# A change to a kernel

A Trainium2 kernel in raw Bass for eight cores. Each change is traced through the code before it is run; then its result is given, and at the end why.

## The inputs

From the reference program:

~~~python
D_MODEL = 1024
BATCH = 8
SEQ = 2048
DEPTH = 1
DEC_BATCH = 128
DEC_SEQ = 8
PAST_LEN = 2048
PAGE_SIZE = 128
HEAD_DIM = 64
H_FOX = 8
H_DIFF = 4
V_DIFF = 2 * HEAD_DIM
W_FOX = H_FOX * HEAD_DIM
W_DIFF_QK = H_DIFF * 2 * HEAD_DIM
W_DIFF_V = H_DIFF * V_DIFF
D_FF = -(-8 * D_MODEL // (3 * 256)) * 256
Q_BLOCK = 128
ALPHA = (2 * DEPTH) ** 0.25
BETA = (8 * DEPTH) ** -0.25
LN_EPS = 1e-5
NEG_INF = -1e30
FORGET_BIAS_INIT = 3.0
COL_SPLITS = (W_FOX, W_FOX, W_FOX, H_FOX, W_DIFF_QK, W_DIFF_QK, W_DIFF_V, D_MODEL, D_MODEL)
D_IN = sum(COL_SPLITS)
def setup_inputs(seed: int = 0) -> dict:
    key = jax.random.key(seed)
    ks = jax.random.split(key, 40)
    n_pages = PAST_LEN // PAGE_SIZE
    n_used = DEC_BATCH * n_pages
    n_phys = (5 * n_used) // 4
    def nrm(k, shape, scale=1.0):
        return jax.random.normal(k, shape, jnp.float32) * scale
    page_table = jax.random.permutation(ks[0], n_phys)[:n_used].reshape(DEC_BATCH, n_pages).astype(jnp.int32)
    return {
        "x_prompt": nrm(ks[1], (BATCH, SEQ, D_MODEL)),
        "x_sample": nrm(ks[2], (DEC_BATCH, DEC_SEQ, D_MODEL)),
        "c_prompt": nrm(ks[3], (BATCH, D_MODEL)),
        "c_sample": nrm(ks[4], (DEC_BATCH, D_MODEL)),
        "cache_k_fox": nrm(ks[5], (DEPTH, n_phys, PAGE_SIZE, H_FOX, HEAD_DIM)),
        "cache_v_fox": nrm(ks[6], (DEPTH, n_phys, PAGE_SIZE, H_FOX, HEAD_DIM)),
        "cache_logf_fox": jax.nn.log_sigmoid(FORGET_BIAS_INIT + nrm(ks[7], (DEPTH, n_phys, PAGE_SIZE, H_FOX))),
        "cache_k_diff": nrm(ks[8], (DEPTH, n_phys, PAGE_SIZE, H_DIFF, 2, HEAD_DIM)),
        "cache_v_diff": nrm(ks[9], (DEPTH, n_phys, PAGE_SIZE, H_DIFF, V_DIFF)),
        "page_table": page_table,
        "w_ada": nrm(ks[10], (DEPTH, D_MODEL, 6 * D_MODEL), 0.5 * D_MODEL ** -0.5),
        "b_ada": nrm(ks[11], (DEPTH, 6 * D_MODEL), 0.01),
        "w_in": nrm(ks[12], (DEPTH, D_MODEL, D_IN), D_MODEL ** -0.5),
        "b_forget": FORGET_BIAS_INIT + nrm(ks[13], (DEPTH, H_FOX), 0.1),
        "lambda_q1": nrm(ks[14], (DEPTH, HEAD_DIM), 0.1),
        "lambda_k1": nrm(ks[15], (DEPTH, HEAD_DIM), 0.1),
        "lambda_q2": nrm(ks[16], (DEPTH, HEAD_DIM), 0.1),
        "lambda_k2": nrm(ks[17], (DEPTH, HEAD_DIM), 0.1),
        "subln_gain": 1.0 + nrm(ks[18], (DEPTH, V_DIFF), 0.02),
        "w_branch_a": nrm(ks[19], (DEPTH, W_FOX, D_MODEL), BETA * W_FOX ** -0.5),
        "w_branch_b": nrm(ks[20], (DEPTH, W_DIFF_V, D_MODEL), BETA * W_DIFF_V ** -0.5),
        "w_out": nrm(ks[21], (DEPTH, D_MODEL, D_MODEL), BETA * D_MODEL ** -0.5),
        "ln1_gain": 1.0 + nrm(ks[22], (DEPTH, D_MODEL), 0.02),
        "ln1_bias": nrm(ks[23], (DEPTH, D_MODEL), 0.02),
        "w_ffn_gate": nrm(ks[24], (DEPTH, D_MODEL, D_FF), BETA * D_MODEL ** -0.5),
        "w_ffn_up": nrm(ks[25], (DEPTH, D_MODEL, D_FF), BETA * D_MODEL ** -0.5),
        "w_ffn_down": nrm(ks[26], (DEPTH, D_FF, D_MODEL), BETA * D_FF ** -0.5),
        "ln2_gain": 1.0 + nrm(ks[27], (DEPTH, D_MODEL), 0.02),
        "ln2_bias": nrm(ks[28], (DEPTH, D_MODEL), 0.02),
    }
~~~

## The kernel

This version passes the check below. Parts that the changes do not touch are left out, as marked.

~~~python
from contextlib import ExitStack
import numpy as np
import concourse.bass as bass
import concourse.mybir as mybir
from concourse.bass_utils import run_bass_kernel_spmd
F32 = mybir.dt.float32
BF16 = mybir.dt.bfloat16
I32 = mybir.dt.int32
AF = mybir.ActivationFunctionType
ALU = mybir.AluOpType
AX = mybir.AxisListType
NCORES = 8
D = 1024
KC = 8
T = 2048
DFF = 2816
FC = 22
DIN = 5128
NR = 17
ALPHA = 2.0 ** 0.25
LN_EPS = 1e-5
# ... lines 22 to 26 left out
NW, NP = 5, 7
LAG = 3
# ... lines 29 to 68 stand in the diff
        self.sem = nc.alloc_semaphore(name)
        self.n = 0
        self.at = {}
        self.last = None
    def up(self, *event, by=1):
        self.n += by
        self.at[event] = self.n
        self.last = event
        return self.sem, by
    def alias(self, *event):
        self.at[event] = self.n
# ... lines 80 to 89 left out
    def wait_ge(self, count, *event):
        value = count.at[event]
        if value > self.passed.get(count, 0):
            self.passed[count] = value
            self.eng.wait_ge(count.sem, value)
# ... lines 95 to 110 left out
        self.scalar_tensor_tensor, self.reciprocal, self.reduce_sum = eng.scalar_tensor_tensor, eng.reciprocal, eng.reduce_sum
# ... lines 112 to 116 left out
def build_program(n_phys):
    nc = bass.Bass("TRN2", target_bir_lowering=False)
    def din(name, shape, dt=F32):
        return nc.dram_tensor(name, list(shape), dt, kind="ExternalInput").ap()
    def dout(name, shape, dt=F32):
        return nc.dram_tensor(name, list(shape), dt, kind="ExternalOutput").ap()
# ... lines 123 to 133 left out
    w_fg = din("w_fg", [D, DFF]); w_fu = din("w_fu", [D, DFF]); w_fd = din("w_fd", [DFF, D])
# ... lines 135 to 140 left out
    mod = nc.dram_tensor("mod", [NR, 4 * D], F32, kind="Internal").ap()
    zkeep = nc.dram_tensor("zkeep", [T, D], F32, kind="Internal").ap()
# ... lines 143 to 170 stand in the diff
            te = e + 1e-3 * (k + 1)
            WUSE += [(te, te, x) for x in item_blocks(n)]
# ... lines 173 to 175 left out
            elif n < 128:
# ... lines 177 to 181 left out
    ORDER = []
    for n, (use, free, x) in enumerate(WUSE):
        ORDER.append((max(use - WLEAD, WUSE[n - NW][1] if n >= NW else -1e6), 0, x))
    for n, (use, x) in enumerate(PUSE):
# ... lines 186 to 192 stand in the diff
    for x in ORDER:
        if x[0] not in ("keys", "vals", "WD"):
            WPLACE[x] = len(WPLACE)
    WLIST = list(WPLACE)
# ... lines 197 to 199 left out
    for ph in (P1F, P1D):
        for nm, b in ph:
# ... lines 202 to 209 left out
            if nm[0] == "V":
                for t in [] if s else range(16):
                    STAGE[(base, t)] = len(STAGE)
                if s or ph is P1F:
                    STAGE[(base, S)] = len(STAGE)
    STAGED = list(STAGE)
    GATED = [(f, c) for p in range(4) for c in range(4) for f in (2 * p, 2 * p + 1)]
    SWILIST = [(hf, f, c) for hf in range(2) for f in range(FC) for c in (2 * hf, 2 * hf + 1) + ((S,) if hf else ())]
# ... lines 218 to 224 stand in the diff
            return es.enter_context(nc.sbuf_tensor(name, list(shape), dt))
        ident_f = sb("ident_f", [128, 128]); ident_b = sb("ident_b", [128, 128], BF16)
# ... lines 227 to 233 left out
        small = sb("small", [128, 48]); stat = sb("stat", [128, 32]); bnst = sb("bnst", [128, 12])
# ... lines 235 to 259 left out
        mrow = [r1d[0:NR, 3072 + i * 256:3328 + i * 256] for i in range(2)]
# ... lines 261 to 285 left out
        oAB = r4[:, 6144:8192].rearrange("p (j d) -> p j d", d=512)
# ... lines 287 to 308 left out
        filled = Count(nc, "psum_filled")
        by_act = Count(nc, "written_by_act"); by_dve = Count(nc, "written_by_dve"); by_pool = Count(nc, "written_by_pool")
# ... lines 311 to 332 left out
        def pe_program(pe):
            held, turn, ring_now = {}, {"g": 0, "s": 0, "o": 0}, ["g"]
            def fill(ring, freed, *key):
                b = RINGS[ring][turn[ring] % len(RINGS[ring])]
                turn[ring] += 1
                if b in held:
                    pe.wait_ge(held[b][0], *held[b][1])
                held[b] = (freed, key)
                bank[key] = b
                return psum[b]
# ... lines 343 to 351 left out
            def w256(*x):
                return weights(*x)[:, :].rearrange("p (k n) -> p k n", n=256)
            def w512(*x):
                return weights(*x)[:, :].rearrange("p (k n) -> p k n", n=512)
            def accumulate(out, pairs):
                for i, (l, r) in enumerate(pairs):
                    ins = pe.matmul(out, lhsT=l, rhs=r, start=(i == 0), stop=(i == len(pairs) - 1))
                return ins
            def done(*x):
                filled.alias("done", *x)
            def score(u):
# ... lines 363 to 365 left out
                for j in range(4):
                    s = pslot(4 * u + j)
                    pe.wait_ge(k_got[s], 4 * u + j)
                    for blk in range(8):
# ... lines 370 to 377 stand in the diff
                pe.matmul(p_[:, 0:1], lhsT=accS[:, :], rhs=ones_f[:, 0:1], start=True, stop=True).then_inc(*filled.up("acc", b))
# ... lines 379 to 382 left out
            def values(u):
                b, pg = u // 4, u % 4
# ... lines 385 to 392 left out
                filled.alias("pv", u)
                if pg == 3:
                    pe.wait_ge(by_dve, "PTnew", 7)
# ... lines 396 to 401 stand in the diff
                if n == 1:
                    pe.wait_ge(by_dve, "oAs")
                    p_ = fill("g", by_act, "oTs")
# ... lines 405 to 407 left out
                if 2 <= n < 6:
                    w = w256("ABs", n - 2)
                    pe.wait_ge(by_act, "oTs")
                    p_ = fill("g", by_dve, "br", S, n - 2)
                    for q in range(2):
                        for br in range(2):
                            c0 = (2 * q + br) * 128
# ... lines 415 to 429 stand in the diff
                    if n < 128 and even(n):
                        score(n // 2)
# ... lines 432 to 438 stand in the diff
            pe.wait_ge(by_dve, "cT")
            p_ = fill("g", by_dve, "modT")
            for b in (4, 5, 6, 7, 0, 1, 2, 3):
                w = w256("ada", b)
# ... lines 443 to 445 left out
                ins.then_inc(*filled.up("ada", b))
                done("ada", b)
            filled.alias("modT")
            def project(ph, i):
# ... lines 450 to 466 left out
                else:
                    ws = [w512(nm, x) for x in range(2)]
# ... lines 469 to 512 left out
            def attend(X):
                nm = "AB"[X]
                V = Vf if X == 0 else Vd
# ... lines 516 to 525 left out
                for i in range(len(PAIRS) + LAG):
                    if i < len(PAIRS):
                        c, p, kb = PAIRS[i]
# ... lines 529 to 541 left out
                    c, p, kb = PAIRS[i]
                    j0, last = max(0, kb - 4 * c), 4 * c + 3
                    if kb == 0:
                        for x in range(2 if X == 0 else 3):
                            o_[x] = fill("o", by_dve, "o", X, c, p, x)
                        pe.wait_ge(by_dve, "V" + nm, 4 * c + 3)
# ... lines 548 to 551 left out
                    for x in range(2):
                        for j in range(j0, 4):
                            if X == 0:
                                out, first, end = o_[x][:, j * 65:(j + 1) * 65], j == 0, j == 3
                            elif j < 3:
# ... lines 557 to 559 left out
                            ins = pe.matmul(out, lhsT=PT[i % NPT][:, x, j * 128:(j + 1) * 128], rhs=V[:, kb, 2 * p + x if X == 0 else p, :],
                                            start=kb == 0 and first, stop=kb == last and end, skip_group_check=True)
# ... lines 562 to 571 stand in the diff
            def rows(b):
                w = w256("ada", b)
                p_ = single(by_dve, "rows", b)
                accumulate(p_[0:NR, 0:256], [(cT[:, k, :], w[:, k, :]) for k in range(KC)]).then_inc(*filled.up("rows", b))
                done("ada", b)
            def branch(i):
                p, c = i // 4, i % 4
                ga, gb, ab = w256("GA", p), w256("GB", p), w256("AB", p)
                for f in (2 * p, 2 * p + 1):
                    q = slice((f % 2) * 128, (f % 2 + 1) * 128)
                    t = slice(c * 512, (c + 1) * 512)
                    for br, w in ((0, ga), (1, gb)):
                        p_ = fill("g", by_act, "gate", f, c, br)
                        accumulate(p_[:, :], [(w[:, k, q], hT[:, k, t]) for k in range(KC)]).then_inc(*filled.up("gate", f, c, br))
# ... lines 586 to 606 left out
            def outproj(t):
                for h in range(2):
                    ws = [w512("WO", 2 * h + i) for i in range(2)]
                    if h == 0:
                        pe.wait_ge(by_dve, "m", 7, t // 4)
                    p_ = fill("g", by_dve, "out", t, h)
                    accumulate(p_[:, :], [(mT[:, k, t * 128:(t + 1) * 128], ws[k // 4][:, k % 4, :]) for k in range(8)]).then_inc(*filled.up("out", t, h))
                if t == 15:
# ... lines 615 to 629 stand in the diff
                        if h == 0:
                            pe.wait_ge(wd_got, "all")
                            pe.wait_ge(by_dve, "a", FC - 1, S if t == S else t // 4)
                        p_ = fill("g", by_dve, "down", t, h)
                        accumulate(p_[:, :], [((aTs[:, f, :] if t == S else aT(f)[:, (t % 8) * 128:(t % 8 + 1) * 128]), wd[:, f, h * 512:(h + 1) * 512])
# ... lines 635 to 659 left out
        def act_program(act):
# ... lines 661 to 669 left out
            def items(ph, i):
                for n in AT.get((ph, i), ()):
                    u = n // 2
                    if n < 128 and even(n):
                        act.wait_ge(by_dve, "sadd", u)
                        if u >= 2:
                            act.wait_ge(filled, "pv", u - 2)
                            act.wait_ge(by_dve, "psum", u - 2)
                        act.activation(out=PTs[u % 2], in_=tmpS[u % 2].rearrange("p (j c) -> p j c", c=128), func=AF.Exp).then_inc(*by_act.up("sexp", u))
                    elif (n < 128 and u % 4 == 0 and u) or n == 128:
                        b = u // 4 - 1
                        act.wait_ge(filled, "sel", b)
                        if b:
                            act.wait_ge(o_got, b - 1)
                        act.copy(out=osel, in_=ps("sel", b)[0:16, :]).then_inc(*by_act.up("sel", b))
# ... lines 685 to 697 stand in the diff
                act.wait_ge(by_dve, "ln1", t)
                act.activation(out=z, in_=z, func=AF.Identity, scale=stat[:, s0 + 2:s0 + 3], bias=stat[:, s0 + 3:s0 + 4]).then_inc(*by_act.up("zn", t))
# ... lines 700 to 703 left out
            def h_by_features(c):
                for k in range(0, KC, 2):
                    i = c * 8 + k
                    act.wait_ge(x_got[i % NX], c, k)
                    act.activation(out=hT[:, k, c * 512:(c + 1) * 512], in_=xin[i % NX], func=AF.Identity, bias=modT[:, SH1 + k, 0:1],
                                   scale=modT[:, SC1 + k, 0:1]).then_inc(*by_act.up("hT", c, k))
# ... lines 710 to 741 left out
                                     in_=ps("bias", hf, q)[:, :].rearrange("p (q b g) -> p q b g", b=8, g=16)).then_inc(*by_act.up("bias", hf, q))
# ... lines 743 to 746 left out
            def attend(X):
                for i in range(len(PAIRS) + LAG):
                    if i < len(PAIRS):
                        c, p, kb = PAIRS[i]
# ... lines 751 to 754 left out
                        if X == 0:
                            for x in range(2):
                                act.activation(out=PT[i % NPT][:, x, j0 * 128:512], in_=ps("e", X, i, x)[:, 0:(4 - j0) * 128], func=AF.Exp,
                                               bias=biasF[:, c, kb, 2 * p + x:2 * p + x + 1], scale=1.0).then_inc(*by_act.up("e", X, i, x))
                        else:
                            b = bank.get(("e", X, i, 0), 4)
                            act.activation(out=PT[i % NPT][:, :, j0 * 128:512],
                                           in_=psall[:, b * 512:(b + 2) * 512].rearrange("p (x q) -> p x q", q=512)[:, :, 0:(4 - j0) * 128], func=AF.Exp,
                                           bias=biasD[:, c, kb, p:p + 1], scale=1.0).then_inc(*by_act.up("e", X, i, 1))
                            by_act.alias("e", X, i, 0)
# ... lines 765 to 775 stand in the diff
                    act.copy(out=QT[:, 4 * X + k, c * 512:(c + 1) * 512], in_=ps("oT", X, c, k)[:, :].bitcast(BF16)[:, 0:512]).then_inc(
                        *by_act.up("oT", X, c, k))
            def branch(i):
                p, c = i // 4, i % 4
                for f in (2 * p, 2 * p + 1):
                    u = 2 * (i // 4 * 4 + c) + f % 2
                    for br in range(2):
# ... lines 783 to 785 left out
                        act.activation(out=gate[u % 2][br], in_=ps("gate", f, c, br)[:, :], func=AF.Tanh, scale=0.5).then_inc(*by_act.up("gate", f, c, br))
# ... lines 787 to 806 left out
                    act.activation(out=sg[u % 2][:, 0:n], in_=ps("gu", f, c, 0)[:, 0:n], func=AF.Silu).then_inc(*by_act.up("gu", f, c, 0))
# ... lines 808 to 840 left out
        def dve_program(dve):
            def own():
                dve.wait_ge(by_dve, *by_dve.last)
            v3 = lambda ap: ap.rearrange("p (s q) -> p s q", q=8)
            hq = lambda ap: ap.rearrange("p j (h q) -> p j h q", q=8)
            def items(ph, i):
                for n in AT.get((ph, i), ()):
                    u = n // 2
                    b, pg = u // 4, u % 4
                    if n < 128 and even(n):
                        tv = tmpS[u % 2].rearrange("p (j c) -> p j c", c=128)
                        sv = ps("sadd", u)[:, :].rearrange("p (j c) -> p j c", c=128)
                        dve.wait_ge(filled, "ss", u)
                        if u == 0:
                            own()
                            dve.wait_ge(by_act, "bias", 1, 1)
                        if u >= 2:
                            dve.wait_ge(by_act, "sexp", u - 2)
                        dve.tensor_tensor(out=hq(tv[:, :, 0:64]), in0=hq(sv[:, :, 0:64]),
                                          in1=biasAll[:, :, b, pg * 4:pg * 4 + 4].rearrange("p h g -> p g h").unsqueeze(3).to_broadcast([128, 4, 8, 8]), op=ALU.add)
# ... lines 861 to 868 stand in the diff
                        if pg == 0:
                            if b:
                                dve.wait_ge(filled, "acc", b - 1)
                            dve.reduce_sum(out=accS[:, :], in_=by_key, axis=AX.X).then_inc(*by_dve.up("psum", u))
                        else:
                            own()
                            dve.reduce_sum(out=pgsum[:, :], in_=by_key, axis=AX.X).then_inc(*by_dve.up("pgsum", u))
                            own()
                            dve.tensor_tensor(out=accS[:, :], in0=accS[:, :], in1=pgsum[:, :], op=ALU.add).then_inc(*by_dve.up("psum", u))
                        if pg == 3:
# ... lines 879 to 886 stand in the diff
                dve.wait_ge(filled, "acc", b)
                own()
                dve.reciprocal(out=small[:, 40:41], in_=ps("rl", b)[:, 0:1]).then_inc(*by_dve.up("rl", b))
                own()
                if b:
                    dve.wait_ge(filled, "sel", b - 1)
                dve.scalar_tensor_tensor(out=om, in0=psum[1][:, :], scalar=small[:, 40:41], in1=maskrow[:, :], op0=ALU.mult, op1=ALU.mult).then_inc(
                    *by_dve.up("om", b))
            def tail(n):
# ... lines 896 to 913 left out
                if n == 1:
                    dve.wait_ge(bcs_got, "sc2")
                    dve.scalar_tensor_tensor(out=Gs, in0=sc2s, scalar=1.0, in1=Gs, op0=ALU.add, op1=ALU.mult).then_inc(*by_dve.up("Gs0"))
                    dve.scalar_tensor_tensor(out=Bs, in0=sc2s, scalar=1.0, in1=Bs, op0=ALU.add, op1=ALU.mult).then_inc(*by_dve.up("Bs0"))
                    dve.tensor_scalar_mul(out=g1s, in0=g1s, scalar1=0.5).then_inc(*by_dve.up("g1s"))
                    own()
                    dve.tensor_tensor(out=Bs, in0=Bs, in1=sh2s, op=ALU.add).then_inc(*by_dve.up("GBs"))
                if 2 <= n < 6:
# ... lines 922 to 926 left out
                    dve.scalar_tensor_tensor(out=htmps[:, 0:512].rearrange("p (x t) -> p x t", t=128), in0=gts[:, 4 * p:4 * p + 4, :], scalar=1.0,
                                             in1=ps("br", S, p)[:, :].rearrange("p (x t) -> p x t", t=128), op0=ALU.add, op1=ALU.mult).then_inc(
# ... lines 929 to 935 stand in the diff
            def rsqrt(x, y, a, *event):
                own()
                dve.tensor_scalar(out=y.bitcast(I32), in0=x.bitcast(I32), scalar1=1, scalar2=None, op0=ALU.logical_shift_right).then_inc(*by_dve.up("half", *event))
                own()
                dve.tensor_scalar(out=y.bitcast(I32), in0=y.bitcast(I32), scalar1=-1.0, scalar2=float(0x5f3759df), op0=ALU.mult, op1=ALU.add)
                dve.tensor_scalar_mul(out=x, in0=x, scalar1=-0.5).then_inc(*by_dve.up("guess", *event))
                for i in range(3):
                    own()
                    dve.tensor_tensor(out=a, in0=y, in1=y, op=ALU.mult).then_inc(*by_dve.up("yy", i, *event))
                    own()
                    dve.tensor_tensor(out=a, in0=a, in1=x, op=ALU.mult).then_inc(*by_dve.up("xyy", i, *event))
                    own()
                    dve.scalar_tensor_tensor(out=y, in0=a, scalar=1.5, in1=y, op0=ALU.add, op1=ALU.mult).then_inc(*by_dve.up("newton", i, *event))
            def moments(z, s0, *event):
                for h in range(2):
                    ins = dve.bn_stats(out=bnst[:, h * 6:(h + 1) * 6], in_=z[:, h * 512:(h + 1) * 512])
                ins.then_inc(*by_dve.up("bn", *event))
                own()
                dve.bn_aggr(out=stat[:, s0:s0 + 2], in_=bnst[:, :]).then_inc(*by_dve.up("mean", *event))
# ... lines 955 to 962 stand in the diff
                    dve.scalar_tensor_tensor(out=stat[:, s0 + 3:s0 + 4], in0=stat[:, s0:s0 + 1], scalar=-1.0, in1=stat[:, s0 + 2:s0 + 3], op0=ALU.mult,
                                             op1=ALU.mult).then_inc(*by_dve.up(*event))
                    if t != S and t >= 2:
                        dve.wait_ge(filled, "h2T", t - 2)
                dve.scalar_tensor_tensor(out=out, in0=tmp, scalar=stat[:, s0 + 2:s0 + 3], in1=B_, op0=ALU.mult, op1=ALU.add).then_inc(*by_dve.up(written, *event[1:]))
            def residual(t, z, tmp, g1):
                for h in range(2):
# ... lines 970 to 974 left out
                    dve.scalar_tensor_tensor(out=z[:, n], in0=z[:, n], scalar=ALPHA, in1=tmp[h], op0=ALU.mult, op1=ALU.add).then_inc(*by_dve.up("z1", t, h))
# ... lines 976 to 1087 left out
            def attend(X):
# ... lines 1089 to 1106 left out
                def finish_diff(c, p):
                    rs = small[:, 24:32].rearrange("p (x j) -> p x j", j=4)
                    main = [ps("o", X, c, p, x)[:, 0:387].rearrange("p (j d) -> p j d", d=129) for x in range(2)]
                    ends = ps("o", X, c, p, 2)[:, 0:258].rearrange("p (x d) -> p x d", d=129)
                    dve.reciprocal(out=rs[:, 0, 0:3], in_=main[0][:, :, 128])
                    dve.reciprocal(out=rs[:, 1, 0:3], in_=main[1][:, :, 128])
                    dve.reciprocal(out=rs[:, :, 3], in_=ends[:, :, 128]).then_inc(*by_dve.up("rs", X, c, p))
# ... lines 1114 to 1116 left out
                    dve.tensor_scalar_mul(out=dd[:, 3, :], in0=ends[:, 0, 0:128], scalar1=rs[:, 0, 3:4])
                    dve.tensor_scalar_mul(out=rs[:, 1, :], in0=rs[:, 1, :], scalar1=lamc[:, 0:1]).then_inc(*by_dve.up("rl", X, c, p))
                    own()
                    for j in range(4):
                        ins = dve.scalar_tensor_tensor(out=dd[:, j, :], in0=main[1][:, j, 0:128] if j < 3 else ends[:, 1, 0:128], scalar=rs[:, 1, j:j + 1],
# ... lines 1122 to 1136 stand in the diff
                        dve.wait_ge(filled, "oT", X, c - 1, 3)
# ... lines 1138 to 1143 stand in the diff
                        if kb >= 4 * c:
                            j0 = kb - 4 * c
                            t = PT[i % NPT][:, :, j0 * 128:(j0 + 1) * 128]
                            dve.wait_ge(by_act, "e", X, i, 1)
                            dve.tensor_tensor(out=t, in0=t, in1=tri_b[:, :].unsqueeze(1).to_broadcast([128, 2, 128]), op=ALU.mult).then_inc(*by_dve.up("cut", X, i))
# ... lines 1149 to 1168 stand in the diff
                    dve.wait_ge(filled, "oT", X, c, k)
                    dve.tensor_copy(out=QT[:, 4 * X + k, c * 512:(c + 1) * 512], in_=ps("oT", X, c, k)[:, :].bitcast(BF16)[:, 0:512]).then_inc(
                        *by_dve.up("oT", X, c, k))
            def rows(b):
                dve.wait_ge(filled, "rows", b)
                dve.wait_ge(ba_got[b % 2], b)
                if b >= 10:
                    dve.wait_ge(mod_out[b % 2], b - 2)
                dve.tensor_tensor(out=mrow[b % 2], in0=ps("rows", b)[0:NR, 0:256], in1=badab[b % 2], op=ALU.add).then_inc(*by_dve.up("rows", b))
# ... lines 1178 to 1197 left out
                    dve.tensor_tensor(out=out, in0=ps("gu", f, c, 1)[:, 0:n], in1=sg[u % 2][:, 0:n], op=ALU.mult).then_inc(*by_dve.up("a", f, c))
# ... lines 1199 to 1318 left out
        def pool_program(pool):
# ... lines 1320 to 1348 left out
            def rows(w, r0, nr, c0, ncols):
                return w[r0:r0 + nr, c0:c0 + ncols].rearrange("(k p) n -> p k n", p=128)
            def gather(out, table, index):
                return pool.indirect_dma_start(out=out, out_offset=None, in_=table, in_offset=bass.IndirectOffsetOnAxis(ap=index, axis=0))
            for x in ORDER:
# ... lines 1354 to 1376 left out
                got = w_got[s]
                if n >= NW:
                    pool.wait_ge(filled, "done", *WLIST[n - NW])
                to256 = wr[s][:, :].rearrange("p (k n) -> p k n", n=256)
                to512 = wr[s][:, :].rearrange("p (k n) -> p k n", n=512)
                nm = x[0][0:2]
                if nm == "ad":
                    pool.dma_start(out=to256, in_=rows(w_ada, 0, D, x[1] * 256, 256)).then_inc(*got.up(*x, by=16))
                    if x[1] == 3:
                        with nc.allow_non_contiguous_dma(reason="eight columns of a row"):
                            pool.dma_start(out=wfa, in_=rows(w_in, 0, D, COL["FA"], 8)).then_inc(*wfa_got.up("wfa", by=16))
                elif nm in ("VA", "VB"):
                    pool.dma_start(out=to512, in_=rows(w_in, x[1] * 512, 512, COL[nm], 512)).then_inc(*got.up(*x, by=16))
                elif nm in COL:
                    pool.dma_start(out=to256, in_=rows(w_in, 0, D, COL[nm] + x[1] * 256, 256)).then_inc(*got.up(*x, by=16))
                elif nm == "AB":
                    pool.dma_start(out=to256[:, 0:4, :], in_=rows(w_ba, 0, 512, x[1] * 256, 256)).then_inc(*got.up(*x, by=16))
                    pool.dma_start(out=to256[:, 4:8, :], in_=rows(w_bb, 0, 512, x[1] * 256, 256)).then_inc(*got.up(*x, by=16))
# ... lines 1395 to 1402 stand in the diff
                        if hf:
                            pool.wait_ge(by_dve, "scan", 0)
                        gather(Lst, clf, ptT[:, hf:hf + 1]).then_inc(*lg_got.up(hf, by=16))
        def sp_program(sp):
# ... lines 1407 to 1410 left out
            def items(ph, i):
                for n in AT.get((ph, i), ()):
                    u = n // 2
                    if (n < 128 and n % 2 and u % 4 == 0 and u) or n == 128:
                        b = u // 4 - 1
                        sp.wait_ge(by_act, "sel", b)
                        sp.dma_start(out=oS[8 * b:8 * b + 8, 0:512], in_=osel[0:8, :]).then_inc(*o_got.up(b, 0, by=16))
                        sp.dma_start(out=oS[8 * b:8 * b + 8, 512:1024], in_=osel[8:16, :]).then_inc(*o_got.up(b, by=16))
                    if n == 129:
                        for t in range(12, 16):
                            sp.wait_ge(z_out[t % 4], t)
                        sp.wait_ge(by_dve, "h2", 15)
                        sp.dma_start(out=sc2s, in_=by_token(SC2)).then_inc(*bcs_got.up("sc2", by=16))
                        for dst, src in ((Gs, every_row(ln1g)), (Bs, every_row(ln1b)), (g1s, by_token(G1)), (sh2s, by_token(SH2))):
                            sp.dma_start(out=dst, in_=src).then_inc(*bcs_got.up("sc2", by=16))
                        for x in range(12, 16):
                            sp.wait_ge(g_out[x % 4], x)
                        sp.dma_start(out=gts, in_=gkeep.rearrange("f p t -> p f t")).then_inc(*g_back.up("all", by=16))
                    if n == 130:
                        sp.wait_ge(by_dve, "oAs")
                        sp.dma_start(out=zs, in_=xs_in).then_inc(*xs2_got.up("xs", by=16))
# ... lines 1432 to 1474 left out
            for i in range(len(P1F)):
# ... lines 1476 to 1491 stand in the diff
                    for f in (i // 4 * 2, i // 4 * 2 + 1):
# ... lines 1493 to 1498 left out
            for b in (22, 23):
                sp.wait_ge(mod_out[b % 2], b)
# ... lines 1501 to 1599 left out
~~~

## The check

Each version is built for the chip and then run in the instruction-level simulator with its race detector on. The run must end, and the outputs must be finite and agree with the reference within bounds. A version can fail by a data race, a semaphore race, a deadlock, NaN or inf, wrong values, a read of memory that it has not written, or a refusal by the build. The simulator fills memory that was never written with NaN and refuses most reads of bytes that still belong to an earlier tile.

## Change 1, to the kernel above

~~~diff
--- before.py
+++ after.py
@@ -29,40 +29,37 @@
 NPT = 4
 NX = 16
 S = "S"
+PAIRS = [(c, p, kb) for c in range(4) for p in range(4) for kb in range(4 * c + 4)]
+STEP = {i: n for n, i in enumerate(i for i, (c, p, kb) in enumerate(PAIRS) if kb % 4 == 2)}
 P1F = [("QA", 0), ("QA", 1), ("QBs", 0), ("QBs", 1), ("KBs", 0), ("KBs", 1), ("VBs", 0), ("KA", 0), ("KA", 1), ("VA", 0)]
 P1D = [("QB", 0), ("QB", 1), ("KB", 0), ("KB", 1), ("VB", 0)]
-LENGTHS = ([("1f", i, {"Q": 15, "K": 15, "V": 20}[n[0]] if n[-1] != "s" else 1.5) for i, (n, _) in enumerate(P1F)]
-           + [("2f", i, 1.3 * (4 * (i // 4) + 4)) for i in range(16)]
-           + [("1d", i, 15) for i in range(5)]
-           + [("2d", i, 1.3 * (4 * (i // 4) + 4)) for i in range(16)]
-           + [("3", i, 14) for i in range(16)]
-           + [("4", i, 11) for i in range(16)]
-           + [("F0", i, 8) for i in range(22)])
+LENGTHS = ([("1f", i, {"Q": 16, "K": 16, "V": 20}[n[0]] if n[-1] != "s" else 2, 0.6) for i, (n, _) in enumerate(P1F)]
+           + [("2f", i, 5.5, 0.8) for i in range(40)]
+           + [("1d", i, 15, 0.6) for i in range(5)]
+           + [("2d", i, 5, 1.0) for i in range(40)]
+           + [("3", i, 14, 0.9) for i in range(16)]
+           + [("4", i, 10, 0.5) for i in range(16)]
+           + [("F0", i, 8, 0.7) for i in range(22)])
 FIRST_ITEM, LAST_ITEM = ("1f", 7), ("F0", 11)
-N_ITEMS = 137
+ITEMS = [0] + [n for u in range(1, 64) for n in (2 * u, 2 * u - 1)] + [127] + list(range(128, 138))
 def make_plan():
-    t, at = 0.0, {}
-    ends = {}
-    for ph, i, dt in LENGTHS:
+    t, done, at, ends, share = 0.0, 0.0, {}, {}, {}
+    for ph, i, dt, w in LENGTHS:
         t += dt
+        done += w * dt
         ends[(ph, i)] = t
-    t0, t1 = ends[FIRST_ITEM], ends[LAST_ITEM]
+        share[(ph, i)] = done
+    t0, t1 = share[FIRST_ITEM], share[LAST_ITEM]
     n = 0
-    for ph, i, dt in LENGTHS:
-        e = ends[(ph, i)]
+    for ph, i, dt, w in LENGTHS:
+        e = share[(ph, i)]
         while n < 129 and e >= t0 + (t1 - t0) * n / 128:
-            at.setdefault((ph, i), []).append(n)
+            at.setdefault((ph, i), []).append(ITEMS[n])
             n += 1
-        if e > t1:
-            if n < N_ITEMS:
-                at.setdefault((ph, i), []).append(n)
-                n += 1
-            if ph == "F0" and i >= 20 and n < N_ITEMS:
-                at.setdefault((ph, i), []).append(n)
-                n += 1
-    while n < N_ITEMS:
-        at.setdefault(("F0", 21), []).append(n)
-        n += 1
+        if e > t1 and n < len(ITEMS):
+            at.setdefault((ph, i), []).append(ITEMS[n])
+            n += 1
+    assert n == len(ITEMS)
     return at, ends
 class Count:
     def __init__(self, nc, name):
@@ -143,28 +140,29 @@
     gkeep = nc.dram_tensor("gkeep", [16, 128, 128], F32, kind="Internal").ap()
     AT, ENDS = make_plan()
     WLEAD, PLEAD = 50.0, 26.0
+    TURN = (3, 5)
     def blocks_of(ph, i):
         if ph == "1f" or ph == "1d":
             nm, b = (P1F if ph == "1f" else P1D)[i]
             return [(nm, 0), (nm, 1)] if nm[0] == "V" else [(nm, b)]
         if ph == "2f":
-            return [("ada", i + 8)]
+            return [("ada", 8 + 4 * c + p) for n, (c, p, kb) in enumerate(PAIRS) if STEP.get(n) == i and kb == 4 * c + 2]
         if ph == "3":
             return [("GA", i // 4), ("GB", i // 4), ("AB", i // 4)] if i % 4 == 0 else []
         if ph == "4":
             return [("WO", n) for n in range(4)] if i == 0 else []
         if ph in ("F0", "F1"):
-            return [("GU", int(ph[1]), i)]
+            return [("FG", int(ph[1]), i // 2), ("FU", int(ph[1]), i // 2)] if i % 2 == 0 else []
         return []
     def item_blocks(n):
         if 131 <= n < 135:
             return [("ABs", n - 131)]
-        return [("WOs", x) for x in range(4)] if n == 135 else []
+        return [("WOs", 2 * (n - 135) + x) for x in range(2)] if n in (135, 136) else []
     WUSE = [(-100.0 + n, -99.0 + n, ("ada", b)) for n, b in enumerate((4, 5, 6, 7, 0, 1, 2, 3))]
     PUSE, pv_at, ss_at, tail_at = [], {}, {}, {}
-    for ph, i, dt in LENGTHS + [("F1", i, 8) for i in range(22)]:
+    for ph, i, dt, _ in LENGTHS + [("F1", i, 8, 0) for i in range(22)]:
         e = ENDS.get((ph, i), ENDS[("F0", 21)] + 100 + 8 * i)
-        held = dt * (4 if ph == "3" else 16 if ph == "4" else 1)
+        held = dt * (4 if ph == "3" else 16 if ph == "4" else 2 if ph[0] == "F" else 1)
         if ph != "2f":
             WUSE += [(e - dt, e - dt + held, x) for x in blocks_of(ph, i)]
         for k, n in enumerate(AT.get((ph, i), ())):
@@ -186,7 +184,7 @@
         ORDER.append((max(use - PLEAD, ss_at[(n - NP) // 4] if n >= NP else -1e6), 1, ("keys", n)))
         ORDER.append((max(pv_at[n // 4] - PLEAD, pv_at[(n - NP) // 4] if n >= NP else -1e6), 1, ("vals", n)))
     for x in range(11):
-        ORDER.append((pv_at[63] + 1 if x < 7 else tail_at[135] + 1, 2, ("WD", x)))
+        ORDER.append((pv_at[63] + 1 if x < 7 else tail_at[136] + 1, 2, ("WD", x)))
     ORDER.sort(key=lambda o: o[0])
     ORDER = [o[2] for o in ORDER]
     WPLACE = {}
@@ -218,7 +216,6 @@
     SWIGLU = {x: n for n, x in enumerate(SWILIST)}
     ZTILES = list(range(16)) + [S]
     ZTURN = {t: n for n, t in enumerate(ZTILES)}
-    PAIRS = [(c, p, kb) for c in range(4) for p in range(4) for kb in range(4 * c + 4)]
     es = ExitStack()
     with es:
         def sb(name, shape, dt=F32):
@@ -370,8 +367,6 @@
                         ins = pe.matmul(p_[:, j * 128 + blk * 16:j * 128 + blk * 16 + 16], lhsT=kpage[s][:, blk * 128:(blk + 1) * 128],
                                         rhs=QBD[:, blk, u // 4, :], start=True, stop=True)
                 ins.then_inc(*filled.up("ss", u))
-                if u and u % 4 == 0:
-                    sums(u // 4 - 1)
             def sums(b):
                 pe.wait_ge(by_dve, "psum", 4 * b + 3)
                 p_ = single(by_dve, "rl", b)
@@ -396,6 +391,7 @@
                     pe.wait_ge(by_dve, "VA", S)
                     pe.matmul(psum[1][0:64, :], lhsT=PTnew[:, b, 0:64], rhs=Vs[:, 0:512], start=False, stop=True)
                     pe.matmul(psum[1][64:128, :], lhsT=PTnew[:, b, 64:128], rhs=Vs[:, 512:1024], start=False, stop=True).then_inc(*filled.up("last", b))
+                    sums(b)
                 if pg == 0 and b:
                     select(b - 1)
             def tail(n):
@@ -415,15 +411,15 @@
                             ins = accumulate(p_[:, c0:c0 + 128], [(w[:, 4 * br + k, q * 128:(q + 1) * 128], oTs[:, 4 * br + k, :]) for k in range(4)])
                     ins.then_inc(*filled.up("br", S, n - 2))
                     done("ABs", n - 2)
-                if n == 6:
+                if n in (6, 7):
+                    h = n - 6
                     pe.wait_ge(by_dve, "mTs", 3)
-                    for h in range(2):
-                        ws = [w512("WOs", 2 * h + i) for i in range(2)]
-                        p_ = fill("g", by_dve, "out", S, h)
-                        accumulate(p_[:, :], [(mTs[:, k, :], ws[k // 4][:, k % 4, :]) for k in range(8)]).then_inc(*filled.up("out", S, h))
-                        done("WOs", 2 * h)
-                        done("WOs", 2 * h + 1)
-                if n == 7:
+                    ws = [w512("WOs", 2 * h + i) for i in range(2)]
+                    p_ = fill("g", by_dve, "out", S, h)
+                    accumulate(p_[:, :], [(mTs[:, k, :], ws[k // 4][:, k % 4, :]) for k in range(8)]).then_inc(*filled.up("out", S, h))
+                    done("WOs", 2 * h)
+                    done("WOs", 2 * h + 1)
+                if n == 8:
                     back(S)
             def items(ph, i):
                 for n in AT.get((ph, i), ()):
@@ -432,7 +428,6 @@
                     elif n < 128:
                         values(n // 2)
                     elif n == 128:
-                        sums(15)
                         select(15)
                     else:
                         tail(n - 129)
@@ -562,10 +557,11 @@
                     ins.then_inc(*filled.up("v", X, i))
                     if kb == last:
                         filled.alias("o", X, c, p)
-                        items("2f" if X == 0 else "2d", c * 4 + p)
                         if X == 0:
                             rows(8 + c * 4 + p)
-                    if c and p == 0 and kb == 3:
+                    if i in STEP:
+                        items("2f" if X == 0 else "2d", STEP[i])
+                    if c and p == 0 and kb == TURN[X]:
                         turned(c - 1)
                 turned(3)
                 ring_now[0] = "g"
@@ -615,15 +611,17 @@
                     for x in range(4):
                         done("WO", x)
             def gate_up(hf, f):
-                w = w256("GU", hf, f)
+                ws, q = (w256("FG", hf, f // 2), w256("FU", hf, f // 2)), slice((f % 2) * 128, (f % 2 + 1) * 128)
                 for c in (2 * hf, 2 * hf + 1) + ((S,) if hf else ()):
                     h, n = (oTs, 128) if c == S else (QT[:, :, c * 512:(c + 1) * 512], 512)
                     if f == 0:
                         pe.wait_ge(by_act, "h2T", S if c == S else 4 * c + 3)
                     for x in range(2):
                         p_ = fill("g", (by_act, by_dve)[x], "gu", f, c, x)
-                        accumulate(p_[:, 0:n], [(w[:, k, x * 128:(x + 1) * 128], h[:, k, :]) for k in range(KC)]).then_inc(*filled.up("gu", f, c, x))
-                done("GU", hf, f)
+                        accumulate(p_[:, 0:n], [(ws[x][:, k, q], h[:, k, :]) for k in range(KC)]).then_inc(*filled.up("gu", f, c, x))
+                if f % 2:
+                    done("FG", hf, f // 2)
+                    done("FU", hf, f // 2)
             def down(hf):
                 for t in list(range(8 * hf, 8 * hf + 8)) + ([S] if hf else []):
                     for h in range(2):
@@ -685,13 +683,15 @@
                     elif n == 130:
                         act.wait_ge(filled, "oTs")
                         act.copy(out=oTs, in_=ps("oTs")[:, :].bitcast(BF16).rearrange("p (k t) -> p k t", t=128)).then_inc(*by_act.up("oTs"))
-                    elif n == 135:
+                    elif n == 136:
                         normal(S, zs)
-                    elif n == 136:
+                    elif n == 137:
                         features(S)
             def deviation(s0, *event):
                 act.wait_ge(by_dve, "mean", *event)
-                act.activation(out=stat[:, s0 + 2:s0 + 3], in_=stat[:, s0 + 1:s0 + 2], func=AF.Sqrt, bias=LN_EPS, scale=1.0).then_inc(*by_act.up("std", *event))
+                act.activation(out=stat[:, s0 + 2:s0 + 3], in_=stat[:, s0 + 1:s0 + 2], func=AF.Ln, bias=LN_EPS, scale=1.0).then_inc(*by_act.up("ln_var", *event))
+                act.wait_ge(by_act, "ln_var", *event)
+                act.activation(out=stat[:, s0 + 2:s0 + 3], in_=stat[:, s0 + 2:s0 + 3], func=AF.Exp, scale=-0.5).then_inc(*by_act.up("rstd", *event))
             def normal(t, z):
                 s0 = 16 if t == S else 4 * (t % 2)
                 deviation(s0, "ln1", t)
@@ -765,11 +765,20 @@
                     if i < LAG:
                         continue
                     c, p, kb = PAIRS[i - LAG]
-                    if kb == 4 * c + 3:
-                        items("2f" if X == 0 else "2d", c * 4 + p)
-                    if c and p == 0 and kb == 3:
+                    if i - LAG in STEP:
+                        items("2f" if X == 0 else "2d", STEP[i - LAG])
+                    if X and kb == 3 and i > LAG + 3:
+                        inverse_rms(*PAIRS[i - LAG - 4][0:2])
+                    if c and p == 0 and kb == TURN[X]:
                         turned(X, c - 1)
+                if X:
+                    inverse_rms(3, 3)
                 turned(X, 3)
+            def inverse_rms(c, p):
+                act.wait_ge(by_dve, "ss", c, p)
+                act.activation(out=small[:, 36:40], in_=small[:, 32:36], func=AF.Ln, bias=LN_EPS, scale=1.0 / 128).then_inc(*by_act.up("ln_ms", c, p))
+                act.wait_ge(by_act, "ln_ms", c, p)
+                act.activation(out=small[:, 36:40], in_=small[:, 36:40], func=AF.Exp, scale=-0.5).then_inc(*by_act.up("rms", c, p))
             def turned(X, c):
                 for k in (0, 2):
                     act.wait_ge(filled, "oT", X, c, k)
@@ -861,8 +870,6 @@
                         dve.tensor_tensor(out=hq(tv[:, :, 64:128]), in0=hq(sv[:, :, 64:128]),
                                           in1=alibS[:, pg * 4:pg * 4 + 4, :].unsqueeze(3).to_broadcast([128, 4, 8, 8]), op=ALU.add).then_inc(
                             *by_dve.up("sadd", u))
-                        if u and pg == 0:
-                            normalize(b - 1)
                     elif n < 128:
                         by_key = PTs[u % 2].rearrange("p j c -> p c j")
                         dve.wait_ge(by_act, "sexp", u)
@@ -879,8 +886,7 @@
                             dve.wait_ge(by_dve, "PTnew", 7)
                             own()
                             dve.tensor_tensor(out=accS[:, :], in0=accS[:, :], in1=PTnew[:, b, :], op=ALU.add).then_inc(*by_dve.up("psum", u))
-                    elif n == 128:
-                        normalize(15)
+                            normalize(b)
                     elif n >= 129:
                         tail(n - 129)
             def normalize(b):
@@ -929,7 +935,7 @@
                         *by_dve.up("br", S, p))
                     own()
                     dve.tensor_tensor(out=mTs[:, 2 * p:2 * p + 2, :], in0=br[:, :, 0, :], in1=br[:, :, 1, :], op=ALU.add).then_inc(*by_dve.up("mTs", p))
-                if n == 6:
+                if n == 7:
                     dve.wait_ge(xs2_got, "xs")
                     residual(S, zs, ltmps, g1s)
                     affine(S, zs, htmps, h2bs, Gs, Bs)
@@ -955,8 +961,7 @@
             def scaled(s0, z, tmp, out, G, B_, read, written, *event):
                 own()
                 dve.scalar_tensor_tensor(out=tmp, in0=z, scalar=stat[:, s0:s0 + 1], in1=G, op0=ALU.subtract, op1=ALU.mult).then_inc(*by_dve.up(read, *event[1:]))
-                dve.wait_ge(by_act, "std", *event)
-                dve.reciprocal(out=stat[:, s0 + 2:s0 + 3], in_=stat[:, s0 + 2:s0 + 3]).then_inc(*by_dve.up("rstd", *event))
+                dve.wait_ge(by_act, "rstd", *event)
                 own()
                 if event[0] == "ln1":
                     t = event[1]
@@ -1122,15 +1127,13 @@
                                                        in1=dd[:, j, :], op0=ALU.mult, op1=ALU.add)
                         if j >= 2:
                             ins.then_inc(*by_dve.up("o", X, c, p, j - 1))
+                def squares(c, p):
                     own()
                     dve.tensor_tensor(out=dsq, in0=dd, in1=dd, op=ALU.mult).then_inc(*by_dve.up("sq", c, p))
                     own()
-                    ss = small[:, 32:36]
-                    dve.reduce_sum(out=ss, in_=dsq, axis=AX.X).then_inc(*by_dve.up("ss", c, p))
-                    own()
-                    dve.tensor_scalar(out=ss, in0=ss, scalar1=1.0 / 128, scalar2=LN_EPS, op0=ALU.mult, op1=ALU.add).then_inc(*by_dve.up("ms", c, p))
-                    own()
-                    rsqrt(ss, small[:, 36:40], small[:, 44:48], c, p)
+                    dve.reduce_sum(out=small[:, 32:36], in_=dsq, axis=AX.X).then_inc(*by_dve.up("ss", c, p))
+                def root_mean_square(c, p):
+                    dve.wait_ge(by_act, "rms", c, p)
                     own()
                     dve.tensor_tensor(out=dd, in0=dd, in1=small[:, 36:40].unsqueeze(2).to_broadcast([128, 4, 128]), op=ALU.mult).then_inc(*by_dve.up("dn", c, p))
                     if p == 0 and c:
@@ -1138,6 +1141,8 @@
                     own()
                     dve.tensor_tensor(out=oAB[:, :, p * 128:(p + 1) * 128], in0=dd, in1=gsub[:, :].unsqueeze(1).to_broadcast([128, 4, 128]), op=ALU.mult).then_inc(
                         *by_dve.up("on", c, p))
+                    if p == 3:
+                        by_dve.alias("oAB", X, c)
                 for i in range(len(PAIRS) + LAG):
                     if i < len(PAIRS):
                         c, p, kb = PAIRS[i]
@@ -1149,20 +1154,27 @@
                     if i < LAG:
                         continue
                     c, p, kb = PAIRS[i - LAG]
+                    if X and kb == 3 and i > LAG + 3:
+                        root_mean_square(*PAIRS[i - LAG - 4][0:2])
                     if kb == 4 * c + 3:
                         dve.wait_ge(filled, "o", X, c, p)
                         own()
                         if X == 0:
                             finish_fox(c, p)
+                            if p == 3:
+                                by_dve.alias("oAB", X, c)
+                            rows(8 + c * 4 + p)
                         else:
                             finish_diff(c, p)
-                        if p == 3:
-                            by_dve.alias("oAB", X, c)
-                        items("2f" if X == 0 else "2d", c * 4 + p)
-                        if X == 0:
-                            rows(8 + c * 4 + p)
-                    if c and p == 0 and kb == 3:
+                    if i - LAG in STEP:
+                        items("2f" if X == 0 else "2d", STEP[i - LAG])
+                    if X and kb == 2 and i > LAG + 2:
+                        squares(*PAIRS[i - LAG - 3][0:2])
+                    if c and p == 0 and kb == TURN[X]:
                         turned(X, c - 1)
+                if X:
+                    squares(3, 3)
+                    root_mean_square(3, 3)
                 turned(X, 3)
             def turned(X, c):
                 for k in (1, 3):
@@ -1395,8 +1407,7 @@
                 elif nm == "WO":
                     pool.dma_start(out=to512, in_=rows(w_out, (x[1] % 2) * 512, 512, (x[1] // 2) * 512, 512)).then_inc(*got.up(*x, by=16))
                 else:
-                    pool.dma_start(out=to256[:, :, 0:128], in_=rows(w_fg, 0, D, x[2] * 128, 128)).then_inc(*got.up(*x, by=16))
-                    pool.dma_start(out=to256[:, :, 128:256], in_=rows(w_fu, 0, D, x[2] * 128, 128)).then_inc(*got.up(*x, by=16))
+                    pool.dma_start(out=to256, in_=rows(w_fg if nm == "FG" else w_fu, 0, D, x[2] * 256, 256)).then_inc(*got.up(*x, by=16))
                 if x == ("QBs", 1):
                     for hf in range(2):
                         pool.wait_ge(by_dve, "made")
@@ -1476,16 +1487,22 @@
                 project("1f", i)
                 items("1f", i)
             sp.wait_ge(by_dve, "PTnew", 7)
-            for i in range(16):
-                b = i + 8
-                items("2f", i)
+            def load_bias(b):
                 sp.dma_start(out=badab[b % 2], in_=every_row(b_ada[0:1, b * 256:(b + 1) * 256], NR)).then_inc(*ba_got[b % 2].up(b, by=16))
-                sp.wait_ge(by_dve, "rows", b)
-                sp.dma_start(out=mod[:, (b - 8) * 256:(b - 7) * 256], in_=mrow[b % 2]).then_inc(*mod_out[b % 2].up(b, by=16))
+            load_bias(8)
+            for i, (c, p, kb) in enumerate(PAIRS):
+                if kb == 4 * c + 3:
+                    b = 8 + 4 * c + p
+                    if b < 23:
+                        load_bias(b + 1)
+                    sp.wait_ge(by_dve, "rows", b)
+                    sp.dma_start(out=mod[:, (b - 8) * 256:(b - 7) * 256], in_=mrow[b % 2]).then_inc(*mod_out[b % 2].up(b, by=16))
+                if i in STEP:
+                    items("2f", STEP[i])
             for i in range(len(P1D)):
                 project("1d", i)
                 items("1d", i)
-            for i in range(16):
+            for i in range(40):
                 items("2d", i)
             for i in range(16):
                 if i % 4 == 3:
~~~

### Trace

1. Hunks in order.
 - Plan: `PAIRS` moves up; `STEP` numbers the attention steps with `kb % 4 == 2`; `LENGTHS` gains a weight; `ITEMS` permutes page items; the tail grows to 138.
 - `blocks_of`: the `ada` blocks of "2f" are keyed through `STEP`; `GU` becomes `FG`/`FU`; `WOs` is split over items 135 and 136; `WD` gates on `tail_at[136]`.
 - PE: `sums` moves from `score` to `values`; tail cases 6, 7 and 8; `items` per `STEP`; `TURN`; `gate_up` with two weight blocks.
 - ACT: item numbers 136 and 137; `Ln`/`Exp` replaces `Sqrt`; `inverse_rms` is added.
 - DVE: `normalize` moves; `finish_diff` splits into `squares` and `root_mean_square`; the `oAB` alias moves; `rows` precedes `items`.
 - Pool: `FG`/`FU` loads. SP: `load_bias` and a loop over `PAIRS`.

2. Counts. Each (c,p) has 4c+4 steps, so c+1 of them have kb%4==2; summed, 4(1+2+3+4)=40. This matches `range(40)` in `LENGTHS` and in SP. `ITEMS`: 0, then 2,1,4,3,…,126,125, then 127, then 128..137. That is 1+126+1+10=138 entries, with positions 0..127 holding page items and position 128 holding item 128.

3. Does `assert n == len(ITEMS)` hold? The `while` places positions 0..128 up to t1=share of ("F0",11). The last one, n=128, needs `e >= t0 + (t1-t0)*128/128`. At F0 11, e is t1; t0+(t1-t0) may round above t1, and then F0 12 places it. The `if e > t1` gives one item each at F0 12..21, which is ten slots. If 128 lands at F0 11, positions 129..137 need nine slots and F0 12..20 supply them. If it slips, F0 12 places 128 in the `while` and then 129 in the `if`, still enough. The assertion holds.

4. The plan's order. score(u) is item 2u and values(u) is 2u+1: score 0, score 1, values 0, score 2, values 1, …, score 63, values 62, values 63. Two scores can be open. `tmpS` and `PTs` have two slots: "sadd" u waits for "sexp" u-2; "sexp" u waits for "pv" u-2 and "psum" u-2. When sexp 2 runs, values 0 has been issued before score 2, so nothing circles.

5. `sums(b)` is now issued at the end of values(4b+3). It waits for `("psum", 4*b+3)`, which DVE raises in item 2u+1 of u=4b+3 before `normalize(b)`. `normalize` waits "acc" b, raised by `sums(b)`. DVE's "psum" waits only "sexp" and "PTnew", so no cycle. For pg 0 of the next group, DVE waits "acc" b-1, already issued.

6. Does `normalize(b)` read finished `psum[1]`? It waits `filled` "acc" b, whose count is above "last" b on the same PE counter, and matmuls complete in program order. The next group's first PV, values(4b+4), overwrites bank 1. The head of `values` is left out (385 to 392). Formerly normalize(b) sat with score(4b+4), before values(4b+4); now it sits with values(4b+3), still before values(4b+4). A wait on "om" is in unseen lines, and its event keeps its name. The `own()` before the reciprocal survives. With pg 3, `small[:,40:41]` stays private to `normalize`.

7. `select(b-1)` in values(4b) follows as before. ACT's "sel" item sits at `u % 4 == 0 and u` with odd n, or, for n even, is caught earlier. SP's uses `n % 2`. Item 128 gives b=15 from u=64. At 128 PE does `select(15)`; `sums(15)` ran in item 127 and `normalize(15)` in item 127. Every engine agrees.
 - `rl`'s bank comes from `single(by_dve, "rl", b)`: ring turns now come in another order, but `held` waits protect the bank: the freed event must already be registered on DVE when tracked. If `pe.wait_ge` looked up `count.at[event]` before DVE's program emitted it, a KeyError would follow; programs already name later-traced events, so lookup must be deferred or two-pass. Lines 80 to 89 are left out.

8. Bank cycles from the ring `g`/`s`/`single`: during attention PE runs LAG ahead. PE at iteration i issues scores for pair i, then PV for i-LAG, then items. DVE does `cut` for i, then i-LAG work. Formerly items ran at kb==last; now at kb%4==2, after PV of that step on PE, and after `e` of i on ACT. PE: item score waits a bank held by some previous fill. DVE: items come after `finish`, before `squares`. ACT: items, then `inverse_rms`, then `turned`.

9. X=1 ordering. For i-LAG=j with kb==2 and j≥3 (`i > LAG+2`), `squares(PAIRS[j-3])` gives j-3: kb=-1 relative, that is, the previous pair's last step. Its `finish_diff` ran at j-3. Good. At j=2, i=LAG+2 is excluded; for later pairs j≥6. At kb==3, `PAIRS[j-4]` is the previous pair's last step; j=3 has i=LAG+3, excluded. For p=0, c=1: j=16+2, giving (0,3). Each pair has at least four steps. With c=0 the last step is kb=3: `root_mean_square(previous)` runs at the top, then `finish_diff` of the current one overwrites `dd`. `dd` is read by the final multiply of `root_mean_square`, same engine, with `own()` before `finish_diff`. Order kept. `dsq` too.

10. ACT's `inverse_rms` at kb==3 waits "ss"; DVE raised it at kb==2. DVE at kb==3 waits "rms". ACT overwrites `small[:,36:40]` from the previous pair: read by DVE's "dn", which precedes "ss" of the next pair in the semaphore count. ACT waits "ss", so this is ordered. DVE overwrites `small[:,32:36]` in `squares`, read by ACT's "ln_ms"; DVE has waited "rms" of the previous pair. Ordered. The wait of ACT on its own `ln_ms` covers the in-place read.
 Cross-item cycle: ACT at kb==3 waits "ss", which sits on DVE after items of the kb==2 step; those wait ACT's "sexp", already earlier in ACT. No cycle.

11. `turned` on X=1 with TURN 5: c≥1 has at least 8 steps, so kb=5 exists at p=0. `oAB` (X,c-1) is aliased in `root_mean_square(c-1,3)` at c's p=0, kb==3, before PE's `turned` at kb 5. X=0 uses kb 3 with `finish_fox` at the previous last. `root_mean_square` for p==0 and c waits ("oT",X,c-1,3); it runs at p=1 kb 3, after `turned` at p=0. The alias takes `self.n`, with "on" as the last up. For (3,3), `squares` and `root_mean_square` come before `turned(X,3)`; on ACT `inverse_rms(3,3)` precedes `turned`. Closed. One question is whether the bank read of `main` is affected: `squares` reads `dd` only.

12. `Ln` with `bias=LN_EPS` as a float, then `Exp` with scale -0.5: rstd=(var+eps)^-0.5. The former `Sqrt` used the same float bias; zero bias and scale floats are in use by `Exp`. `scaled` drops the reciprocal, waits "rstd" on `by_act`, and keeps `own()`. `normal` calls `deviation(s0,"ln1",t)`, then waits "ln1", which now follows "rstd". Other readers of "std" lie in left-out lines; they call `deviation` or `scaled`. `stat` slot reuse was gated by chains unchanged in shape. A next tile's `Ln` into s0+2 follows "mean" of that tile, counted after the earlier `scaled` reads.

13. `own()` after "rstd" in `scaled` formerly waited the reciprocal; now it waits `read`, harmless. `rsqrt` remains defined, possibly used elsewhere.

14. `gate_up`: f even loads FG and FU f//2, 256 columns; 2816/256=11, f//2 reaches 10. Pool's branch order: `nm = x[0][0:2]`; "FG", "FU". Is there a clash with `COL`? `elif nm in COL` comes first; `COL["FA"]` exists, and "FG" is not a column name seen. `NW`=5: FG and FU are both live plus an interleaved ABs or WOs pair: four at most. `held` covers 2 lengths. Item 131 may fall between f even and odd.
 Pool deadlock: slot n waits "done" of WLIST[n-5]. The tail items 131..134 use ABs one each; 135 and 136 use two each. At F0 18, FG, FU live, then WOs0, 1: four slots. With WOs at F0 18 and 19, order by use: FG9, FU9, WOs0, WOs1, WOs2, WOs3, FG10: WOs2 takes its fifth place, index +4; WOs3 is index +5 and waits FG9's done. FG9 ends at f=19, while WOs3 is needed in the items after f=19. PE calls `gate_up` before items, as e is the step's end. If so, FG9 is done first.

15. Exact placement: 128 at F0 11 gives 129 at 12, 135 at 18, 136 at 19, as in step 14; a slip puts 135 at 17, 136 at 18: FG8, FU8, WOs0, 1, then FG9, FU9 by use, WOs2, 3. WOs3 waits WOs1 or so, done earlier. `WD` from x = 7 on waits `tail_at[136]`, set in the plan for n≥128.

16. Tail PE n=8 `back(S)` is item 137; ACT `features(S)` at 137; ACT `normal` at 136 with DVE's residual at n==7, item 136. PE's "out" S 0 in item 135 occupies a `g` bank freed by DVE in item 136. Between them, F0 gate_up fills: PE fills up to the ring and waits on "out" S 0's release, which needs PE's "out" S 1 in item 136. One gate_up with hf=0 makes four fills; the `g` ring's size lies in left-out lines. In phase F0 the ring `g` would have to come round onto that bank. DVE's residual takes h=0 then h=1 at item 136, after its gate_up f=19. Fills between: "out" S 0, four gu, then "out" S 1: five later fills. With PSUM's eight banks, if `g` has at most four, one of the four gu fills reuses S 0's bank and hangs; `attend` sets ring "g" back, and bank 1 was reserved for PV, leaving seven possible. The size is unseen, so this is an open risk, not a finding.

17. SP: `load_bias(b+1)` writes `badab[(b+1)%2]` before waiting "rows" b; its previous reader is rows b-1, waited in the earlier trip. For b=8, load 9 is the first use. `mrow[b%2]` waits `mod_out` b-2. DVE's `rows` comes after `finish_fox` and before items at a last step, whose kb%4 is 3, never a STEP. SP's order suits: loads run one ahead.
 SP items at 2f wait "sel", issued by ACT independently of SP's later loads; DVE's rows b needs `ba_got` b, loaded one pair ahead. ACT's sel waits `o_got` b-1, from SP earlier. No cycle shows.

18. Weighing: the riskiest new access is `small[:,32:40]` shared by DVE and ACT, closed by "ss" and "rms". The remaining doubt is the `g` ring in step 16. No printed line leads to a fault, so the forecast is a pass.

Verdict before the run: it passes the check (chance of passing: 73 in 100).

### Result

The version passed the check. It also gave the right result on a Trainium2 chip.

## Why change 1 passed

A near version deadlocked:

~~~text
DeadlockException: Deadlock detected!
simulate(): machine quiescent with 5 timeline(s) still parked — deadlock:
  Core 0: PE waits for PL, PL waits for PE.
  Core 0: PE is stuck at I-10623 (EventSemaphore, just before kernel.py:355): weights_in_slot1 (Sem105) is 272 and must be >= 288. PL I-19515 (DMACopy, kernel.py:1408) would add 16, but comes 6 instructions after I-19509, where PL is stuck; 4 more instructions would add to it.
[cut]
~~~

From that version to this one:

~~~diff
--- before.py
+++ after.py
@@ -42,5 +42,5 @@
            + [("F0", i, 8, 0.7) for i in range(22)])
 FIRST_ITEM, LAST_ITEM = ("1f", 7), ("F0", 11)
-ITEMS = [0] + [n for u in range(1, 64) for n in (2 * u, 2 * u - 1)] + [127] + list(range(128, 137))
+ITEMS = [0] + [n for u in range(1, 64) for n in (2 * u, 2 * u - 1)] + [127] + list(range(128, 138))
 def make_plan():
     t, done, at, ends, share = 0.0, 0.0, {}, {}, {}
@@ -158,5 +158,5 @@
         if 131 <= n < 135:
             return [("ABs", n - 131)]
-        return [("WOs", x) for x in range(4)] if n == 135 else []
+        return [("WOs", 2 * (n - 135) + x) for x in range(2)] if n in (135, 136) else []
     WUSE = [(-100.0 + n, -99.0 + n, ("ada", b)) for n, b in enumerate((4, 5, 6, 7, 0, 1, 2, 3))]
     PUSE, pv_at, ss_at, tail_at = [], {}, {}, {}
@@ -185,5 +185,5 @@
         ORDER.append((max(pv_at[n // 4] - PLEAD, pv_at[(n - NP) // 4] if n >= NP else -1e6), 1, ("vals", n)))
     for x in range(11):
-        ORDER.append((pv_at[63] + 1 if x < 7 else tail_at[135] + 1, 2, ("WD", x)))
+        ORDER.append((pv_at[63] + 1 if x < 7 else tail_at[136] + 1, 2, ("WD", x)))
     ORDER.sort(key=lambda o: o[0])
     ORDER = [o[2] for o in ORDER]
@@ -412,13 +412,13 @@
                     ins.then_inc(*filled.up("br", S, n - 2))
                     done("ABs", n - 2)
-                if n == 6:
+                if n in (6, 7):
+                    h = n - 6
                     pe.wait_ge(by_dve, "mTs", 3)
-                    for h in range(2):
-                        ws = [w512("WOs", 2 * h + i) for i in range(2)]
-                        p_ = fill("g", by_dve, "out", S, h)
-                        accumulate(p_[:, :], [(mTs[:, k, :], ws[k // 4][:, k % 4, :]) for k in range(8)]).then_inc(*filled.up("out", S, h))
-                        done("WOs", 2 * h)
-                        done("WOs", 2 * h + 1)
-                if n == 7:
+                    ws = [w512("WOs", 2 * h + i) for i in range(2)]
+                    p_ = fill("g", by_dve, "out", S, h)
+                    accumulate(p_[:, :], [(mTs[:, k, :], ws[k // 4][:, k % 4, :]) for k in range(8)]).then_inc(*filled.up("out", S, h))
+                    done("WOs", 2 * h)
+                    done("WOs", 2 * h + 1)
+                if n == 8:
                     back(S)
             def items(ph, i):
@@ -684,7 +684,7 @@
                         act.wait_ge(filled, "oTs")
                         act.copy(out=oTs, in_=ps("oTs")[:, :].bitcast(BF16).rearrange("p (k t) -> p k t", t=128)).then_inc(*by_act.up("oTs"))
-                    elif n == 135:
+                    elif n == 136:
                         normal(S, zs)
-                    elif n == 136:
+                    elif n == 137:
                         features(S)
             def deviation(s0, *event):
@@ -936,5 +936,5 @@
                     own()
                     dve.tensor_tensor(out=mTs[:, 2 * p:2 * p + 2, :], in0=br[:, :, 0, :], in1=br[:, :, 1, :], op=ALU.add).then_inc(*by_dve.up("mTs", p))
-                if n == 6:
+                if n == 7:
                     dve.wait_ge(xs2_got, "xs")
                     residual(S, zs, ltmps, g1s)
~~~

The place most likely to break is the weight ring. It has `NW` = 5 slots, and Pool may refill one only after `pool.wait_ge(filled, "done", *WLIST[n - NW])`. So a block may not be needed by PE before PE has finished the block five places ahead of it in `WLIST`.

In the near version, item 135 used all four `WOs` blocks, one pair after the other, while a `FG`/`FU` pair stays held over two values of f: `done("FG", hf, f // 2)` runs only `if f % 2`. PE called `done` on the first pair before it needed the second, so no more than four were in use at once. But slots come round in ring order, and by use the held pair and the four `WOs` blocks span at least six places, more than the ring's five. The plan puts item 135 at F0 18, an even f, so it came before the pair's `done` at f = 19.

The message fits. PE waits for `weights_in_slot1` to go from 272 to 288. The Pool load that would raise it comes 6 instructions after the one where Pool is stuck, and PE and Pool wait for each other. The two versions have the same line numbers, and kernel.py:1408 is the load under `elif nm == "WO":`, which also serves `WOs`, so PE waits for a block of `w_out`. The block whose `done` holds Pool is not named.

Here `[("WOs", 2 * (n - 135) + x) for x in range(2)]` gives items 135 and 136 two blocks each, and PE's `if n in (6, 7)` runs one half in each. The second pair is needed only at item 136, which the plan puts at the end of F0 19, where `gate_up` releases the `FG`/`FU` pair. ACT's `normal`, DVE's `residual` and the `tail_at[136]` gate on `WD` move one item later with it.

The trace in hindsight. Step 14 gave the deciding reason at its end: `gate_up` of f = 19 comes before item 136, so FG9 is done before the second `WOs` pair is needed. It did not say that a four-block item beside a held pair could fail.

False: step 14's list as an order by use. The last `ABs` block, used after F0 17, stands between FU9 and WOs0, and FG10, used from the start of F0 20, comes 1e-3 before WOs2. `WLIST` also follows `ORDER`, which sorts by the later of `use - WLEAD` and a slot's free time, so "index +5" is not established.

False: step 15, "a slip puts 135 at 17, 136 at 18". As step 3 says, a slip makes F0 12 place both 128 and 129, so 135 stays at F0 18 and 136 at F0 19.

Step 12 leaves out that the new `inverse_rms` passes `bias=LN_EPS` too; it is the same constant.

Steps 5 to 7 and 16 leaned on left-out lines: the head of `values`, how `count.at` is filled before the printed `wait_ge` reads it, the size of ring `g`. Step 16's claim that the release of "out" S 0 needs "out" S 1 is unsupported: `residual` loops `for h in range(2)`, and the lines in it that would show a wait for both halves are left out. The pass settles for this schedule that the `g` ring does not hang between items 135 and 136, and that ACT and DVE share `small` in order.

To carry over. When weight blocks in a fixed ring are held longer, or an item uses several at once, count, in load order, the places from the oldest block still held to the newest one needed before its release, and compare that with the slots, since Pool refills a slot only after the block `NW` places earlier is done.
